# A change to a kernel

A Trainium2 kernel in Tile. Each change is traced through the code before it is run; then its result is given, and at the end why.

## The inputs

From the reference program:

~~~python
D_MODEL = 1024
BATCH = 1
SEQ = 256
DEPTH = 1
RWKV_HEADS = 8
RWKV_HEAD_DIM = 64
RWKV_WIDTH = RWKV_HEADS * RWKV_HEAD_DIM
DECAY_LORA = 64
ICLR_LORA = 64
GN_EPS = 64e-5
ATT_HEADS = 8
ATT_HEAD_DIM = 64
ATT_WIDTH = ATT_HEADS * ATT_HEAD_DIM
KV_LATENT = 128
IDX_HEADS = 8
IDX_HEAD_DIM = 64
TOPK_MAX = 256
Q_BLOCK = 128
NUM_BUCKETS = 32
MAX_DISTANCE = 128
NORM_EPS = 1e-6
COL_SIZES = (RWKV_WIDTH, RWKV_WIDTH, RWKV_WIDTH, DECAY_LORA, ICLR_LORA, RWKV_WIDTH,
             ATT_WIDTH, KV_LATENT, ATT_WIDTH, IDX_HEADS * IDX_HEAD_DIM, IDX_HEAD_DIM, IDX_HEADS,
             D_MODEL, D_MODEL)
N_SHIFT = 3 * RWKV_WIDTH + DECAY_LORA + ICLR_LORA
N_IN = sum(COL_SIZES)
CHUNK = 64
HG_HEADS = 8
HG_DK = 128
HG_DV = D_MODEL // HG_HEADS
HG_KW = HG_HEADS * HG_DK
HG_VW = HG_HEADS * HG_DV
FOX_HEADS = 8
FOX_DH = 128
FOX_W = FOX_HEADS * FOX_DH
MEM_LEN = 256
MEM_HEADS = 4
MEM_DH = D_MODEL // MEM_HEADS
D_FF = 2816
N_BRANCH = 2
EPS = 1e-6
IN_COLS = sum(IN_SPLITS)
def setup_inputs(seed=0):
    out = dict(first_inputs(seed))
    for name, value in second_inputs(seed + 1).items():
        if name != "x":
            out[name + "_2"] = value
    return out
def setup_inputs(seed=0):
    import zlib
    import numpy as np
    out = dict(_drawn_inputs(seed))
    spreads = {}
    factors = {'ada_b': 3.415,
     'norm_g': 3.047,
     'w2': 6.171,
     'k_k': 37.719,
     'k_a': 4.816,
     'lnx_g': 21.274,
     'lnx_b': 46.533,
     'kv_norm_g': 8.0,
     'rel_bias': 4.063,
     'b_gate_2': 8.0,
     'ffn2_pre_g_2': 3.097,
     'ffn2_post_g_2': 4.234}
    for name, (base, spread) in spreads.items():
        noise = np.random.default_rng([zlib.crc32(name.encode()), seed]).standard_normal(out[name].shape)
        drawn = base * np.exp(spread * noise) if base else spread * noise
        out[name] = __import__('jax').numpy.asarray(drawn.astype(out[name].dtype))
    for name, factor in factors.items():
        out[name] = (out[name] * factor).astype(out[name].dtype)
    return out
~~~

## The kernel

This version passes the check below. Parts that the changes do not touch are left out, as marked.

~~~python
import math
from contextlib import ExitStack, contextmanager
import numpy as np
import concourse.bass as bass
import concourse.tile as tile
from concourse import mybir
F32 = mybir.dt.float32
F32R = mybir.dt.float32r
U32 = mybir.dt.uint32
I32 = mybir.dt.int32
AF = mybir.ActivationFunctionType
OP = mybir.AluOpType
AX = mybir.AxisListType
WB = 3
PSUM = bass.MemoryType.PSUM
P = 128
S = 256
D = 1024
EPS = 1e-6
# ... lines 20 to 25 left out
def _order_in1():
    ki = np.arange(3840, 3904)
    o = [np.arange(1536, 1664)]
    o += _blocks(512, 512) + _blocks(0, 512) + _blocks(1024, 512)
    o += [np.arange(2688, 2816), np.concatenate([ki, ki])]
    o += _blocks(3328, 512) + _blocks(2176, 512)
    o += _blocks(1664, 512) + _blocks(2816, 512) + _blocks(3912, 1024) + _blocks(4936, 1024)
    return o
def _order_in2():
# ... lines 35 to 43 left out
    return ([np.arange(s + i * P, s + i * P + P) for a, b, _ in o for s, i in (a, b)],
            [(s, i) for a, b, _ in o for s, i in (a, b)],
            [2 * n for n, (_, _, t) in enumerate(o) if t])
# ... lines 47 to 53 left out
def _plan(nblk, K, tok=()):
# ... lines 55 to 61 left out
    elif K == 4:
        for b in range(0, nblk, 4):
            loads.append([[(j, k) for j in (a, a + 1) for k in range(4)] for a in (b, b + 2)])
    elif K == 22:
        for b in range(0, nblk, 2):
            loads += [_by_k(b, range(4), range(4, 8)), _by_k(b, range(8, 12), range(12, 16)),
                      _by_k(b, range(16, 19), range(19, 22))]
    return loads
IN2_BLOCKS, IN2_WHAT, IN2_TOK = _order_in2()
TOK = {"w_in_2": tuple(IN2_TOK), "w_mkv_2": tuple(range(8, 16, 2))}
# ... lines 72 to 78 stand in the diff
    "ffn1_w_in_2": (_order_ffn(), 8),
    "ffn1_w_down_2": (_blocks(0, 1024), 22),
    "w_in_2": (IN2_BLOCKS, 8),
    "w_branch_a_2": (_blocks(0, 1024), 8),
    "w_branch_b_2": (_blocks(0, 1024), 8),
    "w_out_2": (_blocks(0, 1024), 8),
    "w_mq_2": (_blocks(0, 1024), 8),
# ... lines 86 to 89 left out
COLS = [("norm_g", 8), ("ada_b", 24), ("shift_mu", 13), ("w0", 4), ("a0", 4), ("k_k", 4), ("k_a", 4),
        ("r_k", 4), ("lnx_g", 4), ("lnx_b", 4), ("kv_norm_g", 1), ("c", 8),
        ("ffn1_pre_g_2", 8), ("mix_pre_g_2", 8), ("hg_lb_logits_2", 16),
        ("hg_norm_g_2", 8), ("b_gate_2", 16), ("mem_pre_g_2", 8), ("mem_kv_g_2", 8),
        ("ffn2_pre_g_2", 8)]
ROWS = ["ada_b", "final_g", "ffn1_post_g_2", "mix_post_g_2", "mem_post_g_2", "ffn2_post_g_2"]
# ... lines 96 to 101 left out
def _consts():
    p = np.arange(P)
    ident = (p[:, None] == p[None, :])
    bones = (p[:, None] // 64 == p[None, :] // 64)
    b2 = (p[:, None] // 64 == np.arange(2)[None, :])
    b2 = np.concatenate([b2, np.ones((P, 2))], 1)
# ... lines 108 to 110 left out
    caus = np.concatenate([tri, np.zeros((P, P)), tri], 1)
# ... lines 112 to 116 left out
    parts = [("ident", ident), ("b2", b2), ("bones", bones), ("gmask", g),
             ("caus", caus)]
    parts2 = [("lev", np.concatenate(lev, 1))]
# ... lines 120 to 127 left out
    return (np.concatenate([a for _, a in parts], 1).astype(np.float32),
            np.concatenate([a for _, a in parts2], 1).astype(np.float32), at)
CONST1, CONST2, CONST_AT = _consts()
def _buckets():
# ... lines 132 to 136 left out
    return b[np.concatenate([np.maximum(p - q, 0), p + P - q, np.maximum(p - q, 0)], 1)]
def pack(inputs):
    a = {k: np.asarray(v) for k, v in inputs.items()}
    out = {}
    for name, (blocks, K) in WEIGHTS.items():
        w = a[name][0]
        w = w[:, np.concatenate(blocks)].reshape(K, P, len(blocks), P)
        flat = []
        for load in _plan(len(blocks), K, TOK.get(name, ())):
            tiles = [t for piece in load for t in piece]
            js = np.array([t[0] for t in tiles])
# ... lines 148 to 155 stand in the diff
    out["x"] = np.ascontiguousarray(a["x"][0])
    for name in ROWS:
        out["R_" + name] = np.ascontiguousarray(a[name].reshape(-1)[-D:])
    out["memT"] = featT(a["mem_2"][0])
    cols = []
    for name, n in COLS:
        v = a[name].reshape(-1)
        if name == "shift_mu":
            v = np.concatenate([v[1536:1664], v[512:1024], v[0:512], v[1024:1536]])
        cols.append(v.reshape(n, P).T)
    out["cols"] = np.ascontiguousarray(np.concatenate(cols, 1))
    out["w2a2"] = np.ascontiguousarray(np.concatenate([a["w2"][0], a["a2"][0]], 0))
    out["wukv"] = np.ascontiguousarray(
        np.concatenate([a["w_uk"][0].reshape(P, 512), a["w_uv"][0].reshape(P, 512)], 1))
    wi = a["w_in"][0][:, 3904:3912].reshape(8, P, 8).transpose(1, 0, 2)
    fb = a["w_in_2"][0][:, 7168:7176].reshape(8, P, 8).transpose(1, 0, 2)
    out["w8"] = np.ascontiguousarray(np.concatenate([wi.reshape(P, 64), fb.reshape(P, 64)], 1))
    out["fbias"] = np.ascontiguousarray(a["fox_f_bias_2"][0].reshape(8, 1))
    out["bias"] = np.ascontiguousarray(a["rel_bias"][_buckets()].transpose(2, 0, 1))
    out["const1"] = CONST1
    out["const2"] = CONST2
    return out
class Build:
    def __init__(self, ctx, tc, ins, out, dbg=None, stop=None):
        self.tc, self.nc, self.ins, self.out = tc, tc.nc, ins, out
        self.dbg, self.stop = dbg or {}, stop
# ... lines 182 to 188 stand in the diff
        self.run()
    SIZE = {"X": 2048, "U": 256, "Q": 1024, "Z": 256, "DR": 512, "WR": 512, "V": 256, "V2": 128, "sc": 16, "sv": 2, "GR": 1024, "X2": 2048, "c2": 192, "CR": 384, "XL": 4096, "L": 2048, "M": 1024, "R": 512, "S": 256, "s": 16, "G": 5632}
    def t(self, cls, shape=None, dt=F32, name="t"):
        self.n += 1
        if shape is None:
            shape = [P, self.SIZE[cls]]
        n = int(np.prod(shape[1:]))
        assert n <= self.SIZE[cls], (cls, shape)
        key = cls + self.stream if cls + self.stream in self.pools else cls
        pool, bufs = self.pools[key]
        x = pool.tile([P, self.SIZE[cls]], dt, tag=key, name=f"{name}_{self.n}", bufs=bufs)
        v = x[:shape[0], :n]
        if len(shape) == 3:
            v = v.rearrange("p (a b) -> p a b", a=shape[1])
        elif len(shape) == 4:
            v = v.rearrange("p (a b c) -> p a b c", a=shape[1], b=shape[2])
        elif len(shape) == 5:
            v = v.rearrange("p (a b c d) -> p a b c d", a=shape[1], b=shape[2], c=shape[3])
        return v
    def phase(self, **bufs):
        self.n += 1
        return self.Phase(self, self.tc.tile_pool(name=f"ph{self.n}", bufs=1, reuse_waits="tile"), bufs)
    class Phase:
        def __init__(self, b, cm, bufs):
            self.b, self.cm, self.bufs = b, cm, bufs
        def __enter__(self):
            p = self.cm.__enter__()
            self.b.pools.update({k: (p, n) for k, n in self.bufs.items()})
        def __exit__(self, *a):
            for k in self.bufs:
                del self.b.pools[k]
            return self.cm.__exit__(*a)
    @contextmanager
    def on(self, stream):
        old, self.stream = self.stream, stream
        yield
# ... lines 225 to 233 stand in the diff
        if shape is None:
            return x
        n = int(np.prod(shape[1:]))
        v = x[:, :n]
        if len(shape) == 3:
            v = v.rearrange("p (a b) -> p a b", a=shape[1])
        elif len(shape) == 4:
            v = v.rearrange("p (a b c) -> p a b c", a=shape[1], b=shape[2])
        return v
    def col(self, name, j=0, n=1):
        o, k = COL_AT[name]
        return self.cols[:, o + j:o + j + n]
    def dump(self, name, ap):
        if name in self.dbg:
            self.nc.sync.dma_start(self.dbg[name], ap)
    def gemm(self, wname, rhs, blocks, evac, tail=False):
# ... lines 250 to 254 left out
        psum = {}
        for load in _plan(len(cols), K, tok):
# ... lines 257 to 262 left out
            raw = self.wp.tile([P, 2048], F32, tag="raw", name=f"raw_{self.n}", bufs=3)
            src = self.ins["W_" + wname][off:off + n * P * P].rearrange("(p e) -> p e", p=P)
            if lo is None:
                for q in range(2):
                    nc.sync.dma_start(raw[:, q * D:(q + 1) * D], src[:, q * D:(q + 1) * D])
            else:
                nc.sync.dma_start(raw[:, :n * P], src)
            off += n * P * P
            if j0 in tok and j0 not in psum:
                psum[j0] = [self.acc(), self.acc()]
            at, parts = 0, []
            last = tail and j0 == blocks[-2] and load[-1][-1][1] == K - 1
            for piece in load:
                m = len(piece)
                r = raw[:, at * P:(at + m) * P].rearrange("p (a b) -> p a b", a=m)
                if lo is None:
                    parts.append((piece, (r,)))
                else:
                    if last:
                        w = self.t("L", [P, 2, 8, P], F32R, name="wlast")
                        wh, wl = w[:, 0], w[:, 1]
                    else:
                        wh = self.wp.tile([P, 8, P], F32R, tag="wh", name=f"wh_{self.n}_{at}", bufs=WB)
                        wl = self.wp.tile([P, 8, P], F32R, tag="wl", name=f"wl_{self.n}_{at}", bufs=WB)
                    nc.scalar.activation(wh[:, :m], r, AF.Copy)
                    nc.vector.tensor_tensor(wl[:, :m], r, wh[:, :m].bitcast(F32), OP.subtract)
                    parts.append((piece, (wh, wl)))
                at += m
                if j0 in tok and not last:
                    self.mm_tok(hi, lo, parts.pop(), K, psum[j0], (0, 1), evac)
                elif j0 not in tok:
                    self.mm_feat(hi, lo, parts.pop(), K, psum, evac)
            for tb in range(2):
                for part in parts:
                    self.mm_tok(hi, lo, part, K, psum[j0], (tb,), evac)
    def mm_tok(self, hi, lo, part, K, psum, tbs, evac):
        mm = self.nc.tensor.matmul
        piece, ws = part
        for tb in tbs:
            o = psum[tb]
# ... lines 303 to 314 left out
    def mm_feat(self, hi, lo, part, K, psum, evac):
        mm = self.nc.tensor.matmul
        piece, ws = part
        for i, (j, k) in enumerate(piece):
            if k == 0:
                psum[j] = self.acc()
            o = psum[j]
# ... lines 322 to 327 left out
            if k == K - 1:
                evac(j, psum.pop(j))
    def split(self, hi, lo, src, scale=None):
        nc = self.nc
        if scale is None:
            nc.scalar.activation(hi, src, AF.Copy)
            nc.vector.tensor_tensor(lo, src, hi.bitcast(F32), OP.subtract)
        else:
            nc.scalar.activation(hi, src, AF.Copy, scale=scale)
            nc.vector.scalar_tensor_tensor(lo, src, scale, hi.bitcast(F32), op0=OP.mult, op1=OP.subtract)
    def add_sums(self, ps, sq, first, last):
        for tb in range(2):
            self.nc.tensor.matmul(ps[:, tb:tb + 1], sq[:, tb * P:(tb + 1) * P], self.b2[:, 2:3],
                                  start=(first and tb == 0), stop=(last and tb == 1), skip_group_check=True)
    def rsqrt(self, ps, scale=1.0 / D, eps=EPS):
        nc = self.nc
        n = ps.shape[1]
        m, r = self.t("s", [P, n]), self.t("s", [P, n])
        nc.vector.tensor_scalar(m, ps, scale, eps, op0=OP.mult, op1=OP.add)
        nc.gpsimd.tensor_tensor(r, m, self.mhalf[:, :n], OP.pow)
        return r
# ... lines 349 to 356 left out
    def rows_ps(self, r):
        ps = self.pt([P, S])
        for tb in range(2):
            self.nc.tensor.transpose(ps[:, tb * P:(tb + 1) * P], r[:, tb:tb + 1].to_broadcast([P, P]), self.ident)
        return ps
    def rows(self, r):
        o = self.t("S", name="rows")
        self.nc.vector.tensor_copy(o, self.rows_ps(r))
        return o
    def sq_wide(self, src):
        nc = self.nc
        tot = self.t("R", [P, 2, S], name="sq")
        for q in range(4):
            sq = tot if q == 0 else self.t("R", [P, 2, S], name="sq")
            nc.scalar.activation(sq, src[:, 2 * q:2 * q + 2], AF.Square)
            if q:
                nc.vector.tensor_tensor(tot, tot, sq, OP.add)
        sq = self.t("S", name="sq")
        nc.vector.tensor_tensor(sq, tot[:, 0], tot[:, 1], OP.add)
        ps = self.pt([P, 2])
        self.add_sums(ps, sq, True, True)
        return ps
# ... lines 379 to 381 left out
        ps = self.pt([P, S])
# ... lines 383 to 387 left out
    def row(self, src, cls):
        g = self.t(cls, name="row")
        self.nc.sync.dma_start(g, src[None, :].to_broadcast([P, D]))
        return g
    def features(self, uv, x, tb, g, r=None):
        nc = self.nc
        w = slice(tb * P, tb * P + P)
        if r is not None:
            dg = self.t("S", [P, P], name="diag")
            nc.vector.tensor_scalar(dg, self.ident, r, None, op0=OP.mult)
        for q in range(2):
            with self.on("b" if tb else ""):
                ps = self.pt([P, 4, P])
            for i in range(4):
                b = 4 * q + i
                if r is None:
                    nc.tensor.transpose(ps[:, i], x[:, b * P:(b + 1) * P], self.ident)
                else:
                    nc.tensor.matmul(ps[:, i], x[:, b * P:(b + 1) * P], dg, start=True, stop=True)
            for i in range(4):
                b = 4 * q + i
                self.after = nc.scalar.activation(uv[0][:, b, w], ps[:, i], AF.Copy, scale=g[:, b:b + 1])
                nc.vector.scalar_tensor_tensor(uv[1][:, b, w], ps[:, i], g[:, b:b + 1], uv[0][:, b, w].bitcast(F32),
                                               op0=OP.mult, op1=OP.subtract)
    def run(self):
        nc = self.nc
        with self.phase(X=2, X2=2, sv=2):
            with self.phase(M=9, L=5, R=4, S=4, Sb=2, U=3, Q=4, Z=2, WR=2, s=4, sb=4):
# ... lines 416 to 418 left out
    def first(self):
# ... lines 420 to 424 left out
        for name in ("ident", "bones", "b2", "gmask", "caus"):
# ... lines 426 to 428 left out
        memT = self.t("L", [P, 8, S], name="memT")
        for q in range(4):
            nc.sync.dma_start(memT[:, 2 * q:2 * q + 2], i["memT"][:, 2 * q:2 * q + 2])
        self.mhalf = self.c([P, 16], "mhalf")
        nc.vector.memset(self.mhalf, -0.5)
        self.w2a2 = self.c([P, 512], "w2a2")
        self.wukv = self.c([P, 1024], "wukv")
        self.identr = self.c([P, P], "identr", F32R)
# ... lines 437 to 445 stand in the diff
        st = {}
# ... lines 447 to 459 stand in the diff
        l0, l1 = self.cols[:, o:o + 8], self.cols[:, o + 8:o + 16]
        mx, e0, e1 = self.t("s", [P, 8]), self.t("s", [P, 8]), self.t("s", [P, 8])
        nc.vector.tensor_tensor(mx, l0, l1, OP.max)
        nc.vector.tensor_tensor(e0, l0, mx, OP.subtract)
        nc.vector.tensor_tensor(e1, l1, mx, OP.subtract)
        nc.scalar.activation(e0, e0, AF.Exp)
        nc.scalar.activation(e1, e1, AF.Exp)
        nc.vector.tensor_tensor(e1, e1, e0, OP.add)
        nc.vector.reciprocal(e1, e1)
        lb = self.lb = self.c([P, 2, 8], "lb")
        nc.vector.tensor_tensor(e0, e0, e1, OP.mult)
        nc.vector.tensor_scalar(lb[:, 0], e0, -0.5, 0.5, op0=OP.mult, op1=OP.add)
        nc.vector.tensor_scalar(lb[:, 1], e0, 0.5, 0.5, op0=OP.mult, op1=OP.add)
        sc = self.c([P, 8], "silu_c")
        cc = self.col("c", 0, 8)
        th = self.t("s", [P, 8])
# ... lines 476 to 544 stand in the diff
                ps = self.pt()
                w = slice(512 * q, 512 * q + 512)
# ... lines 547 to 554 stand in the diff
        o, n = COL_AT["shift_mu"]
        mu1 = self.c([P, n], "mu1")
        nc.vector.tensor_scalar(mu1, self.cols[:, o:o + n], -1.0, 1.0, op0=OP.mult, op1=OP.add)
        ckv = self.t("U", [P, S], name="ckv")
        kk = self.t("U", [P, S], name="kidx")
        qi = self.t("Q", [P, 4, S], name="qi")
        qa = self.t("Q", [P, 4, S], name="qa")
        g = []
        z_d = self.dp.tile([P, 8, S], F32, name="z_d")
        wi = self.c([P, 2, 8], "wi")
        rw, ds = self.rwkv(PK, PR, PV, wa), self.dsa(ckv, kk, qi, qa, wi)
        def ev(j, ps):
            if j < 13:
                dst = wa if j == 0 else (PK, PR, PV)[(j - 1) // 4][:, (j - 1) % 4]
                nc.scalar.activation(dst, ps, AF.Copy, scale=mu1[:, j:j + 1])
                nc.vector.scalar_tensor_tensor(dst[:, 1:], ps[:, 0:S - 1], self.col("shift_mu", j), dst[:, 1:],
                                               op0=OP.mult, op1=OP.add)
            elif j < 23:
                dst = ckv if j == 13 else kk if j == 14 else qi[:, j - 15] if j < 19 else qa[:, j - 19]
                if j >= 19:
                    nc.scalar.activation(dst, ps, AF.Copy, scale=0.125)
                else:
                    nc.scalar.activation(dst, ps, AF.Copy)
            else:
                n = j - 23
                if n in (8, 16):
                    g.append(self.t("L", [P, 8, S], name="g"))
                if n < 8:
                    th = self.t("Z", name="th")
                    nc.scalar.activation(th, ps, AF.Tanh, scale=0.5)
                    nc.vector.scalar_tensor_tensor(th, th, 1.0, ps, op0=OP.add, op1=OP.mult)
# ... lines 586 to 604 stand in the diff
        nc.scalar.activation(wt, self.eight(0, hh)[0:8], AF.Copy)
        ps = self.pt([P, 2, 8])
        for tb in range(2):
# ... lines 608 to 614 stand in the diff
        self.dump("ya", ya)
        self.dump("yb", yb)
        ybs = self.t("M", [P, 4, S], F32R, name="ybh"), self.t("M", [P, 4, S], F32R, name="ybl")
        yas = self.t("M", [P, 4, S], F32R, name="yah"), self.t("M", [P, 4, S], F32R, name="yal")
        for y, at, o in ((ya, 0, yas), (yb, 4, ybs)):
            zz = self.t("M", [P, 4, S], name="z")
            nc.gpsimd.dma_start(zz, z_d[:, at:at + 4])
            for b in range(4):
                nc.vector.scalar_tensor_tensor(y[:, b], y[:, b], 0.5, zz[:, b], op0=OP.mult, op1=OP.mult)
                self.split(o[0][:, b], o[1][:, b], y[:, b])
        mh, ml = self.t("L", [P, 8, S], F32R, name="mh"), self.t("L", [P, 8, S], F32R, name="ml")
        def ev_a(j, ps):
            nc.vector.scalar_tensor_tensor(g[0][:, j], g[0][:, j], 1.0, ps, op0=OP.add, op1=OP.mult)
        def ev_b(j, ps):
# ... lines 629 to 631 left out
            self.split(mh[:, j], ml[:, j], m, 0.5)
        self.gemm("w_pa", yas, range(0, 8), ev_a)
        self.gemm("w_pb", ybs, range(0, 8), ev_b)
        gate, fg = self.row(self.gate_d[0], "Q"), self.row(self.ins["R_final_g"], "Q")
        x = self.t("L", [P, 2, D], name="xres")
        nc.sync.dma_start(x, self.ins["x"].rearrange("(t p) d -> p t d", p=P))
        y = self.t("X", [P, 2, D], name="y")
        uv = self.new_uv()
        gp = self.col("ffn1_pre_g_2", 0, 8)
        part = self.t("s", [P, 2, 2, 4])
        ft = {}
        def ev_o(j, tb, ps):
            w = slice(j * P, (j + 2) * P)
            m = self.t("S", name="o")
            nc.vector.tensor_tensor(m, ps, gate[:, w], OP.mult)
# ... lines 647 to 650 left out
            for i in range(2):
                nc.tensor.transpose(ft[j][:, i, tb * P:(tb + 1) * P], y[:, tb, (j + i) * P:(j + i + 1) * P], self.ident)
            for i in range(2 if tb else 0):
                b = j + i
                nc.scalar.activation(uv[0][:, b], ft[j][:, i], AF.Copy, scale=gp[:, b:b + 1])
                nc.vector.scalar_tensor_tensor(uv[1][:, b], ft[j][:, i], gp[:, b:b + 1], uv[0][:, b].bitcast(F32),
                                               op0=OP.mult, op1=OP.subtract)
# ... lines 658 to 660 left out
        self.gemm("w_o", (mh, ml), range(0, 8), ev_o, tail=True)
        ss = self.t("s", [P, 2, 2])
        nc.vector.tensor_reduce(ss, part, axis=AX.X, op=OP.add)
        r1 = self.rsqrt(ss[:, 0])
# ... lines 665 to 667 left out
        r2 = self.rsqrt(m)
        r = self.c([P, 2], "r12")
        nc.vector.tensor_tensor(r, r1, r2, OP.mult)
        for tb in range(2):
            nc.scalar.activation(y[:, tb], y[:, tb], AF.Copy, scale=r1[:, tb:tb + 1])
        self.dump("x1", y)
        return y, uv, r
    def softmax_causal(self, lg):
# ... lines 676 to 678 left out
        for qb in range(2):
            w = slice(0, 128) if qb == 0 else slice(128, 384)
            nc.vector.tensor_reduce(nm[:, qb:qb + 1], lg[:, w], axis=AX.X, op=OP.max, negate=True)
            nc.scalar.activation(pr[:, w], lg[:, w], AF.Exp, bias=nm[:, qb:qb + 1], accum_out=sm[:, qb:qb + 1])
        nc.vector.reciprocal(sm, sm)
        for qb in range(2):
            w = slice(0, 128) if qb == 0 else slice(128, 384)
            nc.scalar.activation(pr[:, w], pr[:, w], AF.Copy, scale=sm[:, qb:qb + 1])
        ps = self.pt([P, 3, P])
        for i in range(3):
            nc.tensor.transpose(ps[:, i], pr[:, i * P:(i + 1) * P], self.ident)
        pT = self.t("R", [P, 384], name="probT")
        nc.scalar.activation(pT, ps.rearrange("p a b -> p (a b)"), AF.Copy)
        return pT
    def dsa(self, ckv, ki, qi, qa, wi):
# ... lines 694 to 697 left out
        ps = self.pt([P, 2])
        self.add_sums(ps, sq, True, True)
        rl = self.rows(self.rsqrt(ps, 1.0 / P))
        lat = self.t("U", [P, S], name="lat")
        stt(lat, ckv, self.col("kv_norm_g"), rl, op0=OP.mult, op1=OP.mult)
        kA = self.t("Q", [P, 4, S], name="kA")
        vA = self.t("Q", [P, 2, 512], name="vA")
        for b in range(4):
            ps = self.pt([P, S])
            nc.tensor.matmul(ps, self.wukv[:, b * P:(b + 1) * P], lat, start=True, stop=True)
            nc.scalar.activation(kA[:, b], ps, AF.Copy)
        for tb in range(2):
            ps = self.pt()
            nc.tensor.matmul(ps, lat[:, tb * P:(tb + 1) * P], self.wukv[:, 512:1024], start=True, stop=True)
            nc.scalar.activation(vA[:, tb], ps, AF.Copy)
        yield
        sc = self.t("R", [P, 384], name="score")
        first = [True, True]
        for qb in (1, 0):
            n = P * (qb + 1)
            so = sc[:, 128:384] if qb else sc[:, 0:128]
# ... lines 719 to 732 left out
        self.dump("score", sc)
        for _ in range(8):
            for so in (sc[:, 128:384], sc[:, 0:128]):
# ... lines 736 to 739 left out
        nc.vector.tensor_scalar(sc, sc, 0.5 * (NEG + REPL), NEG, op0=OP.is_gt, op1=OP.mult)
        sel = self.t("R", [P, 384], F32R, name="sel")
        nc.vector.tensor_tensor(sel, sc, self.caus, OP.min)
        self.dump("sel", sel.bitcast(F32))
        yb = self.t("Q", [P, 4, S], name="yb")
        yield
        for b in range(4):
            po = self.pt([P, S])
            for par in range(2):
                h = 2 * b + par
                q = slice(par * 64, par * 64 + 64)
                bias = self.t("R", [P, 384], name="bias")
                nc.gpsimd.dma_start(bias, self.ins["bias"][h])
                ps = self.pt([P, 384])
                nc.tensor.matmul(ps, self.identr, sel, start=True, stop=False)
# ... lines 755 to 757 left out
                nc.vector.tensor_tensor(lg, ps, bias, OP.add)
# ... lines 759 to 763 left out
            nc.scalar.activation(yb[:, b], po, AF.Copy)
        self.yb = yb
    def rwkv(self, PK, PR, PV, wa):
# ... lines 767 to 770 left out
        ts_(hw[:, 0:4], self.col("w0", 0, 4), 0.5, None, op0=OP.mult)
        ts_(hw[:, 4:8], self.col("a0", 0, 4), 0.5, None, op0=OP.mult)
        tw = self.t("S", name="tw")
        nc.scalar.activation(tw[0:64], wa[0:64], AF.Tanh)
        TW, TA = self.t("M", [P, 4, S], name="TW"), self.t("M", [P, 4, S], name="TA")
        for b in range(4):
            for q, (dst, rhs, r0) in enumerate(((TW, tw, 0), (TA, wa, 64))):
                ps = self.pt([P, S])
                nc.tensor.matmul(ps, self.w2a2[r0:r0 + 64, b * P:(b + 1) * P], rhs[r0:r0 + 64], start=True, stop=True)
                nc.scalar.activation(dst[:, b], ps, AF.Tanh, scale=0.5, bias=hw[:, 4 * q + b:4 * q + b + 1])
        ts_(f(TW), f(TW), HALF_W, HALF_W, op0=OP.mult, op1=OP.add)
        ts_(f(TA), f(TA), 0.5, 0.5, op0=OP.mult, op1=OP.add)
        LS = self.t("M", [P, 4, S], name="LS")
# ... lines 784 to 788 left out
        PP = self.t("M", [P, 4, S], name="PP")
        PI = self.t("M", [P, 4, S], name="PI")
        nc.scalar.activation(f(PP), f(LS), AF.Exp)
        nc.scalar.activation(f(PI), f(LS), AF.Exp, scale=-1.0)
        yield
        KK, SQ = self.t("M", [P, 4, S], name="KK"), self.t("M", [P, 4, S], name="SQ")
        for b in range(4):
            ts_(KK[:, b], PK[:, b], self.col("k_k", b), None, op0=OP.mult)
        nc.scalar.activation(f(SQ), f(KK), AF.Square)
        self.head_rows(SQ, KK, KK, 1.0, None, 1e-24)
        K2 = self.t("M", [P, 4, S], name="K2")
        ka1 = self.t("s", [P, 4])
        ts_(ka1, self.col("k_a", 0, 4), -1.0, 1.0, op0=OP.mult, op1=OP.add)
        for b in range(4):
            ts_(K2[:, b], TA[:, b], self.col("k_a", b), ka1[:, b:b + 1], op0=OP.mult, op1=OP.add)
        tt(f(K2), f(K2), f(PK), OP.mult)
        AR = self.t("L", [P, 4, 4, 2, 64], name="AR")
        BK = self.t("L", [P, 4, 4, 2, 64], name="BK")
# ... lines 807 to 820 left out
        for b in range(4):
            ps = self.pt([P, 4, P])
            for c in range(4):
                nc.tensor.transpose(ps[:, c], BK[:, b, c].rearrange("p a b -> p (a b)"), self.ident)
            nc.scalar.activation(BT[:, 4 * b:4 * b + 4], ps, AF.Copy)
# ... lines 826 to 835 left out
        LB, LT = self.t("M", [64, 32, 32], name="LB"), self.t("M", [64, 32, 32], name="LT")
        TB = self.t("M", [64, 32, 32], name="TB")
        TM = self.t("M", [64, 1024], name="TM")
        TTt = self.t("L", [64, 32, 64], name="TTt")
# ... lines 840 to 842 left out
        for hh in range(2):
            q = slice(32 * hh, 32 * hh + 32)
            for g in range(2):
                nc.scalar.activation(LT[q, 16 * g:16 * g + 16], GM.tiles[g][q, :, q], AF.Copy)
# ... lines 847 to 855 left out
        for hh in range(2):
            q = slice(32 * hh, 32 * hh + 32)
            nc.vector.transpose(TTt[q, :, q].rearrange("p m t -> p t m"), TB[q])
        Tn = self.t("M", [32, 32, 32], name="Tn")
        nc.vector.transpose(Tn.rearrange("p m s -> p s m"), TB[0:32].rearrange("p t s -> p s t"))
        X = self.t("M", [P, 32, 32], name="X")
        for q in range(2):
# ... lines 863 to 866 left out
            nc.scalar.activation(X[32:64, 16 * q:16 * q + 16], ps[32:64], AF.Copy)
# ... lines 868 to 873 left out
        self.dump("TTt", TTt)
        yield
        BV = self.t("M", [P, 4, S], name="BV")
        for b in range(4):
            stt(BV[:, b], PR[:, b], self.col("r_k", b), K2[:, b], op0=OP.mult, op1=OP.mult)
# ... lines 879 to 882 left out
        for c in range(4):
            ps = self.pt([P, 4, P])
            for b in range(4):
                nc.tensor.matmul(ps[64:128, b], PV[:, b, c * 64:c * 64 + 64], self.ident, start=True, stop=True)
            nc.scalar.activation(UV[64:128, c].rearrange("p h v -> p (h v)"),
                                 ps[64:128].rearrange("p a b -> p (a b)"), AF.Copy)
        MVs = {}
        def mv(c):
# ... lines 891 to 894 left out
            nc.scalar.activation(MVs[c].rearrange("p a b v -> p (a b) v"), ps[0:64], AF.Copy)
        Y = self.t("M", [P, 4, S], name="Y")
        ST = None
        mv(0)
        for c in range(4):
# ... lines 900 to 911 left out
            nc.scalar.activation(UV[0:64, c], psu[0:64], AF.Copy)
# ... lines 913 to 931 left out
            nc.scalar.activation(c4(Y)[:, :, c], psy, AF.Copy)
# ... lines 933 to 935 left out
        self.dump("Y", Y)
# ... lines 937 to 941 left out
        SQ2 = self.t("M", [P, 4, S], name="SQ2")
        nc.scalar.activation(f(SQ2), f(Y), AF.Square)
        self.head_rows(SQ2, Y, Y, 1.0 / 64, GN_EPS, None)
        for b in range(4):
            ts_(Y[:, b], Y[:, b], self.col("lnx_g", b), self.col("lnx_b", b), op0=OP.mult, op1=OP.add)
# ... lines 947 to 957 left out
    def head_rows(self, sq, src, dst, scale, eps, floor):
        nc = self.nc
        ps = self.pt([P, 2, 4, 2])
        for tb in range(2):
            for b in range(4):
                nc.tensor.matmul(ps[:, tb, b], sq[:, b, tb * P:(tb + 1) * P], self.b2[:, 0:2], start=True, stop=True)
        m = self.t("s", [P, 16])
        psf = ps.rearrange("p a b c -> p (a b c)")
        if floor is None:
            nc.vector.tensor_scalar(m, psf, scale, eps, op0=OP.mult, op1=OP.add)
# ... lines 968 to 971 left out
        rb = self.t("M", [P, 2, 8, 64], name="rb")
        nc.vector.tensor_copy(rb, r[:, :, :, None].to_broadcast([P, 2, 8, 64]))
        for b in range(4):
            ps = self.pt([P, S])
            for tb in range(2):
                nc.tensor.matmul(ps[:, tb * P:(tb + 1) * P], rb[:, tb, 2 * b:2 * b + 2].rearrange("p a b -> p (a b)"),
                                 self.ident, start=True, stop=True)
# ... lines 979 to 981 left out
    def residual(self, wname, rhs, x, gname, scale, sink):
        nc = self.nc
        g = self.row(self.ins["R_" + gname], "GR")
        d = self.t("L", [P, 2, D], name="d")
        xn = self.t("X", [P, 2, D], name="xn")
        part, tot, ss = self.t("s", [P, 2, 4]), self.t("s", [P, 2]), self.t("sv", [P, 2])
        def ev(j, tb, ps):
            w = slice(j * P, (j + 2) * P)
            sq = self.t("S", name="dsq")
            nc.scalar.activation(sq, ps, AF.Square, accum_out=part[:, tb, j // 2:j // 2 + 1])
            nc.vector.tensor_tensor(d[:, tb, w], ps, g[:, w], OP.mult)
            if j == 6:
                nc.vector.tensor_reduce(tot[:, tb:tb + 1], part[:, tb], axis=AX.X, op=OP.add)
                r = self.rsqrt(tot[:, tb:tb + 1], 1.0 / (D * scale * scale), EPS / (scale * scale))
                for q in range(2):
                    v = slice(512 * q, 512 * q + 512)
                    nc.vector.scalar_tensor_tensor(xn[:, tb, v], d[:, tb, v], r, x[:, tb, v], op0=OP.mult, op1=OP.add)
                sink(tb, xn)
        self.gemm(wname, rhs, range(0, 8), ev, tail=True)
        return xn, ss, d
    def sums(self, x, ss, junk):
        for tb in range(2):
            self.nc.scalar.activation(junk[:, tb], x[:, tb], AF.Square, accum_out=ss[:, tb:tb + 1])
        return ss
    def ffn(self, wname, uv, r):
# ... lines 1007 to 1009 left out
        st = {}
        def ev(j, ps):
            t = self.t("S", name="gu")
            nc.vector.tensor_tensor(t, ps, r, OP.mult)
            if j % 2 == 0:
                nc.scalar.activation(t, t, AF.Silu)
                st[0] = t
            else:
                nc.vector.tensor_tensor(t, t, st.pop(0), OP.mult)
                self.split(gh[:, j // 2], gl[:, j // 2], t)
        self.gemm(wname, uv, range(0, 44), ev)
        return gh, gl
    def block2(self, y):
        nc = self.nc
        with self.phase(G=2, L=3, GR=1, R=2, S=10, s=16):
# ... lines 1025 to 1029 left out
        self.dump("x2", x)
        if self.stop == "f1":
            return
        with self.phase(c2=1, CR=1, V=2, V2=2, sc=2, GR=1, M=2, R=8, L=7, S=10, s=10, sb=8, Rb=3):
# ... lines 1034 to 1036 left out
        with self.phase(R=8, L=5, GR=1, S=10, s=16):
# ... lines 1038 to 1040 left out
        with self.phase(G=2, L=3, GR=1, S=10, s=16):
            g = self.ffn("ffn2_w_in_2", uv, self.rows(self.rsqrt(ss)))
# ... lines 1043 to 1048 left out
    def onward(self, wname, rhs, x, gname, scale, gnext, normed=False):
        nc = self.nc
        uv = self.new_uv()
        gm = self.col(gnext, 0, 8)
        part = self.t("s", [P, 2, 2])
        def sink(tb, xn):
            if normed:
# ... lines 1056 to 1060 left out
                self.features(uv, xn[:, tb], tb, gm, self.rsqrt(s))
            else:
                self.features(uv, xn[:, tb], tb, gm)
        x, ss, d = self.residual(wname, rhs, x, gname, scale, sink)
# ... lines 1065 to 1068 left out
    def mix(self, x, uv):
# ... lines 1070 to 1078 left out
        nc.scalar.activation(fe, fe, AF.Exp, scale=-1.0)
        nc.scalar.activation(fe, fe, AF.Ln, bias=1.0)
        stt(fx, fx, 0.0, fe, op0=OP.min, op1=OP.subtract)
# ... lines 1082 to 1089 left out
        nc.scalar.activation(cs[0:8], cq, AF.Copy, scale=-1.0)
        ps = self.pt([P, S])
        nc.tensor.matmul(ps[32:40], self.ident[0:8, 0:8], cq, start=True, stop=True)
        nc.scalar.activation(ct[32:40], ps[32:40], AF.Copy)
        hs = self.t("sc", [40, 8], name="hs")
# ... lines 1095 to 1107 left out
        st, work, late = {}, [], []
# ... lines 1109 to 1114 left out
        def ev(j, ps, tok=None):
            put(j, ps, tok)
            tick(2, 1)
        def put(j, ps, tok):
# ... lines 1119 to 1145 left out
            else:
                th = self.t("S", name="th")
# ... lines 1148 to 1182 left out
        nc.scalar.activation(kg, ff, AF.Copy, scale=-1.0, bias=1.0)
# ... lines 1184 to 1230 left out
        ps = self.pt([P, 2, P])
# ... lines 1232 to 1247 left out
        nc.scalar.activation(ch, ct, AF.Copy, scale=hs[:, h:h + 1])
        lg = self.pt([P, 384])
        nc.tensor.matmul(lg, self.identr, self.causr, start=True, stop=False)
# ... lines 1251 to 1266 left out
    def mem(self, x, uv, ss):
# ... lines 1268 to 1273 left out
        st = {}
        def ev(j, ps):
            h, w = divmod(j, 2)
            if w == 0:
                st["q"] = self.t("R", [P, 2, S], name="mq")
            nc.vector.scalar_tensor_tensor(st["q"][:, w], ps, 1.0 / math.sqrt(256), rr, op0=OP.mult, op1=OP.mult)
            if w == 0:
                return
            q = st["q"]
            pl = self.pt([P, 2, S])
            for qb in range(2):
                for i in range(2):
                    nc.tensor.matmul(pl[:, qb], q[:, i, qb * P:(qb + 1) * P], mk[:, 2 * h + i],
                                     start=(i == 0), stop=(i == 1))
            nm, sm = self.t("s", [P, 2]), self.t("s", [P, 2])
            pr = self.t("R", [P, 2, S], name="mp")
            nc.vector.tensor_reduce(nm, pl, axis=AX.X, op=OP.max, negate=True)
            for qb in range(2):
                nc.scalar.activation(pr[:, qb], pl[:, qb], AF.Exp, bias=nm[:, qb:qb + 1], accum_out=sm[:, qb:qb + 1])
            nc.vector.reciprocal(sm, sm)
            for qb in range(2):
                nc.vector.tensor_scalar(pr[:, qb], pr[:, qb], sm[:, qb:qb + 1], None, op0=OP.mult)
            p2 = self.pt([P, 2, S])
            for sb in range(2):
                for qb in range(2):
                    nc.tensor.transpose(p2[:, sb, qb * P:(qb + 1) * P], pr[:, qb, sb * P:(sb + 1) * P], self.ident)
            pT = self.t("R", [P, 2, S], name="mpT")
            nc.scalar.activation(pT, p2, AF.Copy)
            for i in range(2):
                po = self.pt([P, S])
                for sb in range(2):
                    nc.tensor.matmul(po, mv[:, sb, h * 256 + i * P:h * 256 + (i + 1) * P], pT[:, sb],
                                     start=(sb == 0), stop=(sb == 1))
                self.split(oh[:, j - 1 + i], ol[:, j - 1 + i], po)
# ... lines 1308 to 1311 left out
def build(ctx, tc, ins, out, dbg=None, stop=None):
    return Build(ctx, tc, ins, out, dbg, stop)
def kernel(**inputs):
# ... lines 1315 to 1320 left out
    for name, a in arrays.items():
        ins[name] = nc.dram_tensor(f"in_{name}", a.shape, mybir.dt.from_np(a.dtype), kind="ExternalInput").ap()
# ... lines 1323 to 1328 left out
~~~

## The check

Each version is built for the chip and then run in the instruction-level simulator with its race detector on. The run must end, and the outputs must be finite and agree with the reference within bounds. A version can fail by a data race, a semaphore race, a deadlock, NaN or inf, wrong values, a read of memory that it has not written, or a refusal by the build. The simulator fills memory that was never written with NaN and refuses most reads of bytes that still belong to an earlier tile. Tile gives a tile its slot at its first write; tiles of one tag take their slots in the order in which the code first writes them, while other ready work may be reordered; a deadlock over slots is found when the kernel is built.

## Change 1, to the kernel above

~~~diff
--- before.py
+++ after.py
@@ -72,7 +72,7 @@
 TOK.update({n: tuple(range(0, 8, 2)) for n in ("w_o", "ffn1_w_down_2", "w_out_2", "w_mo_2", "ffn2_w_down_2")})
 WEIGHTS = {
     "w_mkv_2": (_blocks(0, 2048), 8),
-    "w_in": (_order_in1(), 8),
+    "w_in": (_order_in1()[8:], 8),
     "w_pa": (_blocks(0, 1024), 4),
     "w_pb": (_blocks(0, 1024), 4),
     "w_o": (_blocks(0, 1024), 8),
@@ -148,8 +148,11 @@
             ks = np.array([t[1] for t in tiles])
             flat.append(np.ascontiguousarray(w[ks, :, js, :].transpose(1, 0, 2)).reshape(-1))
         out["W_" + name] = np.concatenate(flat)
-    ada = a["ada_w"][0].reshape(8, P, 3, 1024)
-    out["ada"] = np.ascontiguousarray(ada.transpose(2, 0, 1, 3)).reshape(-1)
+    w = a["w_in"][0][:, np.concatenate(_order_in1()[:8])]
+    out["w_in_a"] = np.ascontiguousarray(w.reshape(8, P, D))
+    ada = a["ada_w"][0].reshape(8, P, 3, 8, P)
+    out["ada"] = np.ascontiguousarray(ada[:, :, :2].transpose(3, 1, 0, 2, 4)).reshape(8, P, 2, D)
+    out["ada_g"] = np.ascontiguousarray(ada[:, :, 2]).reshape(8, P, D)
     def featT(x):
         return np.ascontiguousarray(x.reshape(S, 8, P).transpose(2, 1, 0))
     out["xT"] = featT(a["x"][0])
@@ -182,7 +185,9 @@
         self.cp = ctx.enter_context(tc.tile_pool(name="cp", bufs=1))
         self.wp = ctx.enter_context(tc.tile_pool(name="wp", bufs=1))
         self.dp = ctx.enter_context(tc.tile_pool(name="dp", bufs=1, space=bass.MemoryType.DRAM))
-        self.ps = ctx.enter_context(tc.tile_pool(name="ps", bufs=1, space=PSUM))
+        self.ctx = ctx
+        self.ps_cm = tc.tile_pool(name="ps0", bufs=1, space=PSUM, reuse_waits="tile")
+        self.ps, self.nacc = self.ps_cm.__enter__(), 2
         self.n = 0
         self.pools = {}
         self.stream = ""
@@ -225,9 +230,12 @@
         self.stream = old
     def c(self, shape, name, dt=F32):
         return self.cp.tile(shape, dt, tag=name, name=name)
+    def psum(self):
+        self.ps_cm.__exit__(None, None, None)
+        self.ps, self.nacc = self.ctx.enter_context(self.tc.tile_pool(name="ps", bufs=1, space=PSUM, reuse_waits="tile")), 4
     def acc(self):
         self.n += 1
-        return self.ps.tile([P, S], F32, tag="acc", name=f"acc_{self.n}", bufs=4)
+        return self.ps.tile([P, S], F32, tag="acc", name=f"acc_{self.n}", bufs=self.nacc)
     def pt(self, shape=None):
         self.n += 1
         x = self.ps.tile([P, 512], F32, tag="side" + self.stream, name=f"side{self.stream}_{self.n}", bufs=2)
@@ -437,9 +445,10 @@
         self.w8h, self.w8l = self.c([P, 2, 8, 8], "w8h", F32R), self.c([P, 2, 8, 8], "w8l", F32R)
         self.fb = self.c([8, 1], "fb")
         m32 = self.t("L", [P, 8, S], name="m32")
-        mrow = self.rows_ps(self.rsqrt(self.sq_wide(memT)))
         for b in range(8):
-            nc.vector.scalar_tensor_tensor(m32[:, b], memT[:, b], self.col("mem_kv_g_2", b), mrow, op0=OP.mult, op1=OP.mult)
+            nc.scalar.activation(m32[:, b], memT[:, b], AF.Copy, scale=self.col("mem_kv_g_2", b))
+        rm = self.c([P, 2], "rm")
+        mrow = self.t("Z", name="mrow")
         mg = self.t("X2", [P, 8, S], F32R, name="mghi"), self.t("X2", [P, 8, S], F32R, name="mglo")
         self.mk_d = self.dp.tile([P, 8, S], F32, name="mk_d")
         self.mv_d = self.dp.tile([P, 2, D], F32, name="mv_d")
@@ -447,13 +456,13 @@
         def ev_mk(j, ps):
             if j % 2 == 0:
                 st["k"] = self.t("WR", [P, 2, S], name="mk")
-            nc.scalar.activation(st["k"][:, j % 2], ps, AF.Copy)
+            nc.vector.tensor_tensor(st["k"][:, j % 2], ps, mrow, OP.mult)
             if j % 2:
                 nc.gpsimd.dma_start(self.mk_d[:, j - 1:j + 1], st["k"])
         def ev_mv(j, tb, ps):
             if tb == 0:
                 st["v"] = self.t("WR", [P, 2, S], name="mv")
-            nc.scalar.activation(st["v"][:, tb], ps, AF.Copy)
+            nc.scalar.activation(st["v"][:, tb], ps, AF.Copy, scale=rm[:, tb:tb + 1])
             if tb:
                 nc.gpsimd.dma_start(self.mv_d[:, :, (j - 8) * P:(j - 6) * P], st["v"])
         o, _ = COL_AT["hg_lb_logits_2"]
@@ -476,69 +485,87 @@
         nc.scalar.activation(th, cc, AF.Tanh, scale=0.5)
         nc.vector.tensor_scalar(th, th, 0.5, 0.5, op0=OP.mult, op1=OP.add)
         nc.vector.tensor_tensor(sc, th, cc, OP.mult)
-        mod = self.c([P, 16], "mod")
-        def ada_load(th, q, acc):
-            raw = self.t("M" if th < 2 else "Q", name="ada")
-            e = (th * 8 + q) * P * D
-            nc.sync.dma_start(raw, i["ada"][e:e + P * D].rearrange("(p e) -> p e", p=P))
-            if q == 0:
-                nc.vector.tensor_scalar(acc, raw, sc[:, 0:1], None, op0=OP.mult)
-            else:
-                nc.vector.scalar_tensor_tensor(acc, raw, sc[:, q:q + 1], acc, op0=OP.mult, op1=OP.add)
-        def ada_cols(th, acc):
-            ps = self.pt([P, 8])
+        mod = self.c([P, 8, 2], "mod")
+        sg = self.c([P, 8], "sg")
+        ada_b = self.col("ada_b", 0, 16).rearrange("p (t k) -> p k t", t=2)
+        xT = self.t("L", [P, 8, S], name="xT")
+        hh = self.t("L", [P, 8, S], F32R, name="hhi"), self.t("L", [P, 8, S], F32R, name="hlo")
+        xrow = self.t("Z", name="xrow")
+        def ada_load(k, acc):
+            for half in range(2):
+                raw = self.t("M", [P, 4, S], name="ada")
+                nc.sync.dma_start(raw, i["ada"][k][:, half].rearrange("p (a b) -> p a b", a=4))
+                for q in range(4):
+                    if half + q == 0:
+                        nc.vector.tensor_scalar(acc, raw[:, q], sc[:, 0:1], None, op0=OP.mult)
+                    else:
+                        n = 4 * half + q
+                        nc.vector.scalar_tensor_tensor(acc, raw[:, q], sc[:, n:n + 1], acc, op0=OP.mult, op1=OP.add)
+        def chunk(k):
+            acc = self.t("S", name="ada_s")
+            ada_load(k, acc)
+            raw = self.t("M", name="wraw")
+            nc.sync.dma_start(raw, i["w_in_a"][k])
+            wh = self.wp.tile([P, 8, P], F32R, tag="wh", name=f"wha_{k}", bufs=WB)
+            wl = self.wp.tile([P, 8, P], F32R, tag="wl", name=f"wla_{k}", bufs=WB)
+            r = raw.rearrange("p (a b) -> p a b", a=8)
+            nc.scalar.activation(wh, r, AF.Copy)
+            nc.vector.tensor_tensor(wl, r, wh.bitcast(F32), OP.subtract)
+            ps = self.pt([P, 2])
+            for n in range(2):
+                nc.tensor.matmul(ps[:, n:n + 1], acc[:, n * P:(n + 1) * P], self.b2[:, 2:3], start=(n == 0),
+                                 stop=(n == 1), skip_group_check=True)
+            nc.vector.tensor_tensor(mod[:, k], ps, ada_b[:, k], OP.add)
+            nc.vector.scalar_tensor_tensor(sg[:, k:k + 1], mod[:, k, 1:2], 1.0, self.col("norm_g", k), op0=OP.add, op1=OP.mult)
+            t = self.t("S", name="h")
+            nc.vector.scalar_tensor_tensor(t, xT[:, k], sg[:, k:k + 1], xrow, op0=OP.mult, op1=OP.mult)
+            nc.scalar.activation(hh[0][:, k], t, AF.Identity, bias=mod[:, k, 0:1])
+            nc.vector.scalar_tensor_tensor(hh[1][:, k], t, mod[:, k, 0:1], hh[0][:, k].bitcast(F32), op0=OP.add, op1=OP.subtract)
             for j in range(8):
-                nc.tensor.matmul(ps[:, j:j + 1], acc[:, j * P:(j + 1) * P], self.b2[:, 2:3], start=True, stop=True)
-            nc.vector.tensor_tensor(mod[:, 8 * th:8 * th + 8], ps, self.col("ada_b", 8 * th, 8), OP.add)
-        a0, a1 = self.t("Q", name="ada0"), self.t("Q", name="ada1")
-        todo = [(0, q, a0) for q in range(8)] + [(1, q, a1) for q in range(8)]
-        def ada_next(n):
-            for a in todo[:n]:
-                ada_load(*a)
-            del todo[:n]
+                o = win[j // 2][:, (j % 2) * S:(j % 2 + 1) * S]
+                for n, (a, b) in enumerate(((wh, hh[0]), (wh, hh[1]), (wl, hh[0]))):
+                    nc.tensor.matmul(o, a[:, j], b[:, k], start=(k == 0 and n == 0 and j % 2 == 0),
+                                     stop=(k == 7 and n == 2), skip_group_check=True)
+        def mem_k(p):
+            self.gemm("w_mkv_2", (m32, None), range(2 * p, 2 * p + 2), ev_mk)
         w8 = self.t("U", [P, 128], name="w8")
-        self.gemm("w_mkv_2", (m32, None), range(0, 2), ev_mk)
-        ada_next(3)
-        self.gemm("w_mkv_2", (m32, None), range(2, 4), ev_mk)
-        xT = self.t("L", [P, 8, S], name="xT")
+        win = [self.ps.tile([P, 512], F32, tag="win", name=f"win_{n}", bufs=4) for n in range(4)]
+        mem_k(0)
         nc.sync.dma_start(xT, i["xT"])
-        ada_next(3)
-        rx = self.rows_ps(self.rsqrt(self.sq_wide(xT)))
-        for b in range(8):
-            nc.vector.tensor_tensor(xT[:, b], xT[:, b], rx, OP.mult)
-        for b in range(8):
-            self.split(mg[0][:, b], mg[1][:, b], m32[:, b])
-        self.gemm("w_mkv_2", (m32, None), range(4, 6), ev_mk)
-        ada_next(4)
+        nc.vector.tensor_copy(rm, self.rsqrt(self.sq_wide(memT)))
+        nc.vector.tensor_copy(mrow, self.rows_ps(rm))
+        nc.vector.tensor_copy(xrow, self.rows_ps(self.rsqrt(self.sq_wide(xT))))
+        chunk(0)
+        chunk(1)
+        mem_k(1)
+        chunk(2)
+        chunk(3)
+        mem_k(2)
+        chunk(4)
+        chunk(5)
+        mem_k(3)
         nc.sync.dma_start(c1[:, P + 4:], i["const1"][:, P + 4:])
-        nc.scalar.activation(self.identr, self.ident, AF.Copy)
-        self.gemm("w_mkv_2", (m32, None), range(6, 8), ev_mk)
-        ada_next(4)
-        self.gemm("w_mkv_2", mg, range(8, 10), ev_mv)
-        ada_next(2)
         nc.sync.dma_start(w8, i["w8"])
         nc.sync.dma_start(self.w2a2, i["w2a2"])
         nc.sync.dma_start(self.fb, i["fbias"])
-        self.gemm("w_mkv_2", mg, range(10, 12), ev_mv)
+        chunk(6)
+        chunk(7)
+        nc.scalar.activation(self.identr, self.ident, AF.Copy)
         f = lambda x: x.rearrange("p a b c -> p (a b c)")
         self.split(f(self.w8h), f(self.w8l), w8)
-        ada_cols(0, a0)
-        ada_cols(1, a1)
-        sg = self.c([P, 8], "sg")
-        nc.vector.tensor_scalar(sg, mod[:, 8:16], 1.0, None, op0=OP.add)
-        nc.vector.tensor_tensor(sg, sg, self.col("norm_g", 0, 8), OP.mult)
-        hh = self.t("L", [P, 8, S], F32R, name="hhi"), self.t("L", [P, 8, S], F32R, name="hlo")
         for b in range(8):
-            nc.vector.tensor_scalar(xT[:, b], xT[:, b], sg[:, b:b + 1], mod[:, b:b + 1], op0=OP.mult, op1=OP.add)
-            self.split(hh[0][:, b], hh[1][:, b], xT[:, b])
-        self.dump("h", xT)
-        self.gemm("w_mkv_2", mg, range(12, 16), ev_mv)
+            self.split(mg[0][:, b], mg[1][:, b], m32[:, b])
         nc.sync.dma_start(self.wukv, i["wukv"])
         self.gate_d = self.dp.tile([1, D], F32, name="gate_d")
         def gate():
             a2 = self.t("Q", name="ada2")
             for q in range(8):
-                ada_load(2, q, a2)
+                raw = self.t("Q", name="ada")
+                nc.sync.dma_start(raw, i["ada_g"][q])
+                if q == 0:
+                    nc.vector.tensor_scalar(a2, raw, sc[:, 0:1], None, op0=OP.mult)
+                else:
+                    nc.vector.scalar_tensor_tensor(a2, raw, sc[:, q:q + 1], a2, op0=OP.mult, op1=OP.add)
             g = self.t("M", [1, D], name="gate")
             nc.sync.dma_start(g, i["R_ada_b"][None, :])
             for q in range(2):
@@ -547,8 +574,10 @@
                 nc.tensor.matmul(ps[0:1], self.b2[:, 2:3], a2[:, w], start=True, stop=True)
                 nc.vector.tensor_tensor(g[:, w], ps[0:1], g[:, w], OP.add)
             nc.gpsimd.dma_start(self.gate_d, g)
-        return self.block1(hh, gate)
-    def block1(self, hh, ada_gate):
+        def mem_v(p):
+            self.gemm("w_mkv_2", mg, range(8 + 2 * p, 10 + 2 * p), ev_mv)
+        return self.block1(hh, gate, win, mem_v)
+    def block1(self, hh, ada_gate, win, mem_v):
         nc = self.nc
         PK, PR, PV = (self.t("M", [P, 4, S], name=n) for n in ("pk", "pr", "pv"))
         wa = self.t("S", name="wdad")
@@ -586,19 +615,24 @@
                     nc.gpsimd.dma_start(z_d[:, n], th)
                 else:
                     nc.scalar.activation(g[-1][:, n % 8], ps, AF.Tanh, scale=0.5)
-            if j in (0, 4, 8):
+            if j in (0, 4):
                 go(rw, 1)
-            elif j > 8:
-                go(rw, 3 if j < 22 else 1)
+            elif j > 13:
+                go(rw, 3 if j < 25 else 1)
             if j in (14, 18) or j > 18:
                 go(ds, 2 if j > 21 else 1, "b")
         def go(gen, n, stream=""):
             with self.on(stream):
                 for _ in range(n):
                     next(gen, None)
-        self.gemm("w_in", hh, range(0, 2), ev)
+        evn = lambda j, ps: ev(j + 8, ps)
+        for j in range(8):
+            ev(j, win[j // 2][:, (j % 2) * S:(j % 2 + 1) * S])
+        self.psum()
         ada_gate()
-        self.gemm("w_in", hh, range(2, 14), ev)
+        self.gemm("w_in", hh, range(0, 6), evn)
+        for p in range(4):
+            mem_v(p)
         on_b = self.on("b")
         on_b.__enter__()
         wt = self.t("S", [8, S], name="wt")
@@ -608,7 +642,7 @@
             nc.tensor.transpose(ps[:, tb], wt[:, tb * P:(tb + 1) * P], self.ident[0:8, 0:8])
         nc.vector.tensor_copy(wi, ps)
         on_b.__exit__(None, None, None)
-        self.gemm("w_in", hh, range(14, 47), ev)
+        self.gemm("w_in", hh, range(6, 39), evn)
         go(rw, 99)
         go(ds, 99, "b")
         ya, yb = self.ya, self.yb
~~~

### Trace

**Step 1. The hunks in order.**
- WEIGHTS: `w_in` loses its first 8 blocks and keeps 39.
- pack: new `w_in_a` (8,P,D), `ada` (8,P,2,D) and `ada_g` (8,P,D).
- `__init__`: PSUM pool `ps0` is opened by hand, `nacc` = 2.
- `psum()` closes it and opens `ps` with `nacc` = 4; `acc()` uses `nacc`.
- `m32` becomes memT times gain. New `rm` (tag "rm") and `mrow` (tag Z, 256 floats).
- `ev_mk` multiplies by `mrow`; `ev_mv` scales by `rm`.
- The ada code is replaced by `ada_load`, `chunk`, `mem_k`, four `win` banks and a new call order. The gate reads `ada_g`.
- block1 evacuates `win`, calls `self.psum()`, and shifts the gemm ranges by 8. The `go` conditions change.

**Step 2. Packing and indices.**
`ada` reshapes to (8,P,3,8,P) with axes q, p, th, k, c. `[:, :, :2].transpose(3, 1, 0, 2, 4)` gives k, p, q, th, c, which reshapes to (8,P,2,D). Half 0 holds q = 0..3, each with 256 values (th, c). `raw[:, q]` is then the 256 columns for input block 4*half+q, which matches `n = 4 * half + q`. The sum over partitions by `b2[:, 2:3]` gives shift in column 0 and scale in column 1. `ada_b` is viewed as `"p (t k) -> p k t"`, so `[:, k]` is (shift, scale). These agree.

`w_in_a[k]` is P by 1024, and `wh[:, j]` is block j of row block k. Blocks 0..7 cover `wa`, four PK and three PR blocks. The remaining 39 run as 0..5 and 6..38, and `evn` adds 8, so j covers 8..13 and 14..46. That closes.

**Step 3. PSUM banks.**
In `ps0`: acc 2 + side 2 + win 4 = 8 banks. Is stream "b" used before `self.psum()`? During `ev(0..7)` only `go(rw,1)` at j = 0 and 4 runs, with stream "". The `go(ds, ..., "b")` condition needs j = 14 or more. In `ps`: 4 + 2 + 2 = 8. Both fit exactly.

**Step 4. Accumulation in `win`.**
Each bank holds two column groups. On k = 0, j = 0, n = 0, `start` is true and clears the bank's bits. j = 1, k = 0 has start False and finds its bits clear, so it overwrites. The Trainium skill's PSUM page gives this as a valid idiom: first_mm only on the first matmul in the bank, with disjoint columns. A middle trip, k = 3, only adds. At k = 7, n = 2, `stop` is set. The chunk's `ps` uses the same form for its two columns. No clearing of a live group is seen.

**Step 5. Algebra of the memory keys and values.**
Keys are feature by token, so `mrow` along the free axis is the right factor. Values are token by feature, so `rm[:, tb:tb + 1]` per partition is right. `m32` without the row factor feeds both paths once. The values agree, provided that `mrow` and `rm` exist when they are read.

**Step 6. Who writes `mrow` and `rm` before the first read?**
`mrow = self.t("Z", name="mrow")` only names a tile. Its only printed write is `nc.vector.tensor_copy(mrow, self.rows_ps(rm))`. The new call order is:
1. `win = [...]`
2. `mem_k(0)`
3. `nc.sync.dma_start(xT, i["xT"])`
4. `nc.vector.tensor_copy(rm, self.rsqrt(self.sq_wide(memT)))`
5. `nc.vector.tensor_copy(mrow, ...)`
6. `xrow`, then `chunk(0)` and the rest.

`mem_k(0)` runs `self.gemm("w_mkv_2", (m32, None), range(0, 2), ev_mk)`. Could the evacuation be deferred past that call? Blocks 0 and 1 are not in TOK for `w_mkv_2` (that is 8, 10, 12, 14), so each piece goes through `self.mm_feat(hi, lo, parts.pop(), K, psum, evac)`. In it, `if k == K - 1: evac(j, psum.pop(j))` calls the closure immediately. The raw tile holds 2048 floats, 16 blocks, which is 2 columns by 8 k; the gemm covers all k of both columns, because `psum` is local to it and nothing later would finish them.

So `ev_mk(0, ps)` emits `nc.vector.tensor_tensor(st["k"][:, j % 2], ps, mrow, OP.mult)` inside `mem_k(0)`, before any instruction writes `mrow`. The same happens for j = 1.

**Step 7. Can scheduling repair the order?**
Dependencies are taken from instructions in the order that they are traced. The read comes first in that order, so the later copy is a write after a read and not a producer. The tile also takes its slot only at its first write, and no write precedes this read. `Z` has 2 slots, and nothing in the printed code used Z earlier. The bytes are therefore never written: the read is either caught as such or returns the NaN filling. Keys for features 0..255 of the memory would be lost. The three later calls `mem_k(1..3)` follow the copy and are in order.

**Step 8. The other new reads, briefly.**
`xrow` is written before `chunk(0)`. `rm` is first read by `rows_ps`, after its copy, and by `ev_mv` only in `mem_v` inside block1. `sc` is computed before `chunk`. `xT` is loaded before `sq_wide(xT)`. `self.mhalf`, needed by `rsqrt`, is set much earlier. `identr` is written before `dsa` uses it. `b2` lies in the first columns of `c1`; its early load lines are left out.

**Step 9. Pool tags and generator order.**
L receives memT, m32, xT, hhi and hlo, five tiles, the same as before. Z holds mrow and xrow, both finished before `th` at j = 23. Q is less loaded, since ada0 and ada1 are gone. M now sees PV at j = 9..12 before the rwkv segment formerly run at j = 8. Live by then are at most PK, PR, PV, TA, LS, PP, PI, KK and K2, nine against nine slots. Lines 784-788 and 807-820 are left out, so that count cannot be fully closed, but no tenth live tile is seen.

**Step 10. Operand legality.**
The `ev_mk` multiply has one PSUM input and one SBUF input. `tensor_copy(mrow, rows_ps)` has a single PSUM input. `chunk` adds `ps` from PSUM to `ada_b` in SBUF. GpSimd touches no PSUM in the new lines.

**Step 11. Weighing.**
The certain fault is the read of `mrow` in `mem_k(0)`, which precedes its only write on every schedule. The M slot count is only a possibility and ranks below it. The forecast is a failure by a read of memory never written. NaN in an output would be the same fault seen later, and a refusal at build would be another face of it.

Verdict before the run: it reads memory that it has not written, or goes out of bounds (chance of passing: 3 in 100).

### Result

The version read memory that it had not written, or went out of bounds.

~~~text
RuntimeError: Attempt to read data for sbuf tensor mrow_5_99 (id: 18) accessed memory that's uninitialized
~~~

## Trying a fix

Step 6 already found this: `mrow_5_99` in the message is the Z tile `mrow`, read by the `ev_mk` multiply inside `mem_k(0)`. The repair must trace `rm` and then `mrow` before that call; moving the call keeps the row factor in the evacuation, as the change intended.

~~~diff
--- before.py
+++ after.py
@@ -531,8 +531,8 @@
         w8 = self.t("U", [P, 128], name="w8")
         win = [self.ps.tile([P, 512], F32, tag="win", name=f"win_{n}", bufs=4) for n in range(4)]
+        nc.vector.tensor_copy(rm, self.rsqrt(self.sq_wide(memT)))
+        nc.vector.tensor_copy(mrow, self.rows_ps(rm))
         mem_k(0)
         nc.sync.dma_start(xT, i["xT"])
-        nc.vector.tensor_copy(rm, self.rsqrt(self.sq_wide(memT)))
-        nc.vector.tensor_copy(mrow, self.rows_ps(rm))
         nc.vector.tensor_copy(xrow, self.rows_ps(self.rsqrt(self.sq_wide(xT))))
         chunk(0)
~~~

Both `rm` and `mrow` now have producers ahead of the first evacuation, and the later `mem_k` calls and `xrow` keep their order. No tile or bank is added: Z still holds two tiles and `ps0` eight banks. The remaining risk lies in what the first fault hid, chiefly the handover from `ps0` to `ps`. That looks sound but rests partly on left-out lines. Chance of passing: 85 in 100.

The patched version passed the check.

The run confirms that tracing the copies into `rm` and `mrow` ahead of `mem_k(0)` cures the fault; the patched version was not run on a chip. The change is kept whole. Another place to mend is `ev_mk`: store the product unscaled and multiply by `mrow` later.

## Why change 1 failed

The rule that decides the case comes from the code and the check's own terms: a closure's reads are traced where the gemm runs it, and Tile can order a read only after writes traced before it. Before the change, `mrow` was computed ahead of the loop that scaled `m32`, and `ev_mk` only copied its product, so the closure itself read no factor that had to be written first.

A chip would likely be harmed too (not run): keys for features 0 to 255 would be scaled by whatever bytes the slot held, then stored to `mk_d`.

The trace in hindsight. The forecast before the first run was right. Step 6 decided it, by following the first gemm call down to its evacuation, and step 7 correctly ruled out rescheduling as a rescue.

Recounted, and holding: 2 + 2 + 4 banks in `ps0` and 4 + 2 + 2 in `ps` make 8 each; 2048 floats hold 16 blocks, or 2 columns by 8 `k`.

Step 9's M count rested partly on left-out lines, and step 8 left the early load of `b2` to unseen lines. The first message came from the simulator, so the build had found no deadlock over the M slots; it did not settle the load of `b2`. The patched version differs only in the order of the same calls, so its pass settles that doubt too, for the simulator.

To carry over. When a factor is moved from a gemm's input into its evacuation closure, find the first gemm call that uses the closure and check that the factor's write is traced before that call.
